# A change to a kernel

A Trainium2 kernel in Tile for eight cores. Each change is traced through the code before it is run; then its result is given, and at the end why.

## The inputs

From the reference program:

~~~python
D_MODEL = 1024
BATCH = 1
SEQ = 1024
DEPTH = 1
MIX_WIDTH = D_MODEL
CONV_WIDTH = MIX_WIDTH // 2
CONV_GROUPS = 8
CONV_K = 3
RET_WIDTH = MIX_WIDTH - CONV_WIDTH
RET_HEADS = 4
RET_HEAD_DIM = RET_WIDTH // RET_HEADS
RET_CHUNK = 128
ROPE_BASE = 10000.0
D_FF = 4 * D_MODEL
NORM_EPS = 1e-6
IN_COLS = 3 * CONV_WIDTH + 4 * RET_WIDTH
kernel_name = "hymba_conv_retention_hybrid"
_drawn_inputs = setup_float32
def setup_float32(seed: int = 0) -> dict:
    key = jax.random.key(0)
    ks = jax.random.split(key, 11)
    f32 = jnp.float32
    x = jax.random.normal(ks[0], (BATCH, SEQ, D_MODEL), f32)
    norm1_g = 1.0 + 0.05 * jax.random.normal(ks[1], (D_MODEL,), f32)
    w_in = jax.random.normal(ks[2], (D_MODEL, IN_COLS), f32) * D_MODEL ** -0.5
    conv_w = jax.random.normal(ks[3], (CONV_K, CONV_WIDTH), f32) * CONV_K ** -0.5
    conv_norm_g = 1.0 + 0.05 * jax.random.normal(ks[4], (CONV_WIDTH,), f32)
    ret_norm_g = 1.0 + 0.05 * jax.random.normal(ks[5], (RET_WIDTH,), f32)
    w_out = jax.random.normal(ks[6], (MIX_WIDTH, D_MODEL), f32) * MIX_WIDTH ** -0.5
    norm2_g = 1.0 + 0.05 * jax.random.normal(ks[7], (D_MODEL,), f32)
    w_up = jax.random.normal(ks[8], (D_MODEL, D_FF), f32) * D_MODEL ** -0.5
    w_down = jax.random.normal(ks[9], (D_FF, D_MODEL), f32) * D_FF ** -0.5
    final_norm_g = 1.0 + 0.05 * jax.random.normal(ks[10], (D_MODEL,), f32)
    return {"x": x, "norm1_g": norm1_g, "w_in": w_in, "conv_w": conv_w,
            "conv_norm_g": conv_norm_g, "ret_norm_g": ret_norm_g, "w_out": w_out,
            "norm2_g": norm2_g, "w_up": w_up, "w_down": w_down,
            "final_norm_g": final_norm_g}
def setup_float32(seed=0):
    import zlib
    import numpy as np
    out = dict(_drawn_inputs(seed))
    spreads = {}
    factors = {'ret_norm_g': 3.195, 'conv_norm_g': 2.812}
    for name, (base, spread) in spreads.items():
        noise = np.random.default_rng([zlib.crc32(name.encode()), seed]).standard_normal(out[name].shape)
        drawn = base * np.exp(spread * noise) if base else spread * noise
        out[name] = __import__('jax').numpy.asarray(drawn.astype(out[name].dtype))
    for name, factor in factors.items():
        out[name] = (out[name] * factor).astype(out[name].dtype)
    return out
def setup_inputs():
    return {k: jnp.asarray(v).astype(jnp.bfloat16) for k, v in setup_float32(0).items()}
~~~

## The kernel

This version passes the check below.

~~~python
import numpy as np
import ml_dtypes
from concourse import mybir, bass
from concourse.libnrt import PhysicalAddress, get_dma_mask_from_physical, logical_to_physical_core_id
from concourse.kernels.custom_comms.operand import DstId, remote_transfer
BF = mybir.dt.bfloat16
F32 = mybir.dt.float32
AF = mybir.ActivationFunctionType
ALU = mybir.AluOpType
ET = mybir.EngineType
EPS = 1e-6
def input_shard_spec():
    return {
        "x": (None, "hbm", None),
        "w_up": (None, "hbm"),
        "w_down": (None, "hbm"),
        "final_norm_g": ("hbm",),
    }
def _tables():
    bf = lambda a: np.ascontiguousarray(a.astype(np.float32)).astype(ml_dtypes.bfloat16)
    ident = np.eye(128)
    swap = np.zeros((128, 128))
    for j in range(128):
        swap[(j + 64) % 128, j] = 1.0
    ones = np.full((128, 128), 1.0 / 128)
    blk = np.kron(np.eye(2), np.full((64, 64), 1.0 / 64))
    cst = bf(np.concatenate([ident, swap, ones, blk], axis=1))
    inv = 1.0 / (10000.0 ** (np.arange(64) / 64.0))
    cs = np.zeros((2, 128, 1024))
    for half in range(2):
        ang = inv[:, None] * (np.arange(512) + 512 * half)[None, :]
        cs[half, :, :512] = np.concatenate([np.cos(ang)] * 2, axis=0)
        cs[half, :, 512:] = np.concatenate([-np.sin(ang), np.sin(ang)], axis=0)
    dec = np.zeros((4, 128, 1024))
    zeta = np.zeros((4, 128, 4), np.float32)
    r = np.arange(512)
    for h in range(4):
        lg = np.log(1.0 - 2.0 ** (-5.0 - h))
        f = r[None, :] - np.arange(128)[:, None]
        dec[h, :, :512] = np.where(f >= 0, np.exp(lg * np.maximum(f, 0)), 0.0) * 128 ** -0.5
        dec[h, :, 512:] = np.exp(lg * (r + 1.0))[None, :]
        zeta[h] = (np.exp(lg * (511.0 - r)) * 128 ** -0.5).reshape(4, 128).T
    return cst, bf(cs.reshape(256, 1024)), bf(dec.reshape(512, 1024)), zeta.reshape(512, 4)
def _phys(lg, arm):
    return logical_to_physical_core_id(lg, arm.node_id_4, trn_type="TRN2")
def _engines(arm, targets):
    base = arm.logical % 128 - arm.logical % 8
    me = arm.pa.phys
    phs = [_phys(base + t, arm) for t in targets]
    legal = [get_dma_mask_from_physical(me, p) for p in phs]
    per = 16 // len(targets)
    order = sorted(range(len(targets)), key=lambda i: bin(legal[i]).count("1"))
    taken, masks = 0, [0] * len(targets)
    narrow = 0
    for l in legal:
        if bin(l).count("1") < 16:
            narrow |= l
    for i in order:
        free = legal[i] & ~taken
        pick = [e for e in range(16) if free >> e & 1 and not narrow >> e & 1]
        pick += [e for e in range(16) if free >> e & 1 and narrow >> e & 1]
        if bin(legal[i]).count("1") < 16:
            pick = [e for e in range(16) if free >> e & 1]
        pick = pick[:per]
        masks[i] = sum(1 << e for e in pick)
        taken |= masks[i]
    return [(PhysicalAddress.from_phys(p), m) for p, m in zip(phs, masks)]
def _xfer(pa, mask, sem, src, dst):
    return remote_transfer(dst_ids=[DstId(rid=pa.rid, pnc=pa.pnc)], dma_engine_mask=mask,
                           remote_sem=sem.sem, src=src, dst=dst)
def kernel(tc, ins, outs):
    nc = tc.nc
    out = outs[0][0]
    x = ins["x"][0]
    cst_np, cs_np, dec_np, zeta_np = _tables()
    cst_d = nc.inline_tensor(cst_np, name="cst_d")
    cs_d = nc.inline_tensor(cs_np, name="cs_d")
    dec_d = nc.inline_tensor(dec_np, name="dec_d")
    zeta_d = nc.inline_tensor(zeta_np, name="zeta_d")
    PE, ACT, DVE, POOL, SP = nc.tensor, nc.scalar, nc.vector, nc.gpsimd, nc.sync
    SYNC = mybir.DependencyInfo(mybir.DependencyClass.Sync, mybir.DependencyReason.DATA)
    with tc.sbuf_pool(name="sb", bufs=1) as sb, tc.psum_pool(name="ps", bufs=8) as ps:
        def bank(name, dt=F32, w=512):
            return ps.tile([128, w], dt, name=name, tag="b")
        flow = []
        def bulk(out_, in_, depth=3, after=()):
            d = SP.dma_start(out=out_, in_=in_)
            if len(flow) >= depth:
                tc.add_manual_dep(d.ins, flow[-depth].ins.name, SYNC, reason="pace")
            for a in after:
                tc.add_manual_dep(d.ins, a.ins.name, SYNC, reason="pace")
            flow.append(d)
            return d
        xq = [sb.tile([128, 2, 1024], BF, name=f"xq{i}", tag="big4", bufs=4) for i in range(2)]
        xt = [xq[t // 2][:, t % 2, :] for t in range(4)]
        cst = sb.tile([128, 512], BF, name="cst")
        g1v = sb.tile([8, 128], BF, name="g1v")
        ACT.dma_start(out=cst[:, 0:128], in_=cst_d[:, 0:128])
        for t in range(2):
            SP.dma_start(out=xt[t], in_=x[128 * t:128 * t + 128, :])
        ACT.dma_start(out=g1v[:], in_=ins["norm1_g"][:].rearrange("(k p) -> k p", p=128))
        for t in range(2, 4):
            ACT.dma_start(out=xt[t], in_=x[128 * t:128 * t + 128, :])
        nc.scalar.preload_act_table_set("natural_log_exp_and_others")
        ident, swap, ones, blk = (cst[:, 128 * i:128 * i + 128] for i in range(4))
        sin = sb.tile([128, 128], BF, name="sin")
        halo = sb.tile([128, 2], BF, name="halo")
        YR = sb.tile([128, 8, 128], BF, name="YR")
        YC = sb.tile([128, 8, 128], BF, name="YC")
        xr = [sb.tile([128, 512], BF, name=f"xr{s}") for s in range(2)]
        u2P = sb.tile([128, 4, 256], BF, name="u2P")
        ss2P = sb.tile([128, 2], F32, name="ss2P")
        hP = [sb.tile([128, 4, 256], BF, name=f"hP{g}") for g in range(4)]
        PIECES = ((0, 0, 512), (1, 0, 256), (1, 256, 256))
        gat = [sb.tile([128, 8, w // 2 + 1], F32, name=f"gat{i}") for i, (_, _, w) in enumerate(PIECES)]
        warm = sb.tile([128, 512], BF, name="warm")
        DVE.memset(warm[:], 0.0)
        DVE.memset(sin[:], 0.0)
        DVE.memset(halo[:], 0.0)
        eps = sb.tile([128, 1], F32, name="eps")
        DVE.memset(eps[:], EPS)
        pid = SP.partition_id()
        half = SP.snap(pid % 2, min_val=0, max_val=1)
        head = SP.snap(pid // 2, min_val=0, max_val=3)
        hc = SP.snap(head * 128, min_val=0, max_val=384)
        win = ins["w_in"][:].rearrange("(k p) c -> p k c", p=128)
        wz = {}
        wpair = {}
        def load_w(nm, j):
            if nm in "kq":
                wpair["v" if nm == "k" else "g"] = w2 = sb.tile([128, 2, 8, 128], BF, name="wz_" + nm, tag="big4", bufs=4)
                wz[nm] = w2[:, 0]
            elif nm in wpair:
                wz[nm] = wpair[nm][:, 1]
            else:
                wz[nm] = sb.tile([128, 8, 128], BF, name="wz_" + nm)[:]
            bulk(wz[nm], win[:, :, bass.ds(hc + j * 512, 128)], depth=4)
        vec = sb.tile([9, 128], BF, name="vec")
        cs = sb.tile([128, 1024], BF, name="cs")
        dec = sb.tile([128, 1024], BF, name="dec")
        zeta = sb.tile([128, 4], F32, name="zeta")
        load_w("k", 4)
        bulk(cs[:], cs_d[bass.ds(half * 128, 128), :], depth=4)
        load_w("v", 5)
        SP.dma_start(out=cst[:, 128:512], in_=cst_d[:, 128:512])
        SP.dma_start(out=zeta[:], in_=zeta_d[bass.ds(hc, 128), :])
        load_w("q", 3)
        load_w("g", 6)
        bulk(dec[:], dec_d[bass.ds(hc, 128), :], depth=4)
        load_w("cc", 1)
        SP.dma_start(out=vec[0:4, :], in_=ins["norm2_g"][:].rearrange("(k p) -> k p", p=128)[bass.ds(half * 4, 4), :])
        SP.dma_start(out=vec[4:7, :], in_=ins["conv_w"][:, bass.ds(hc, 128)])
        SP.dma_start(out=vec[7:8, :], in_=ins["conv_norm_g"][:].rearrange("(a c) -> a c", a=1)[:, bass.ds(hc, 128)])
        SP.dma_start(out=vec[8:9, :], in_=ins["ret_norm_g"][:].rearrange("(a c) -> a c", a=1)[:, bass.ds(hc, 128)])
        load_w("ch", 2)
        load_w("cb", 0)
        wo = sb.tile([128, 8, 512], BF, name="wo")
        wov = ins["w_out"][:].rearrange("(k p) c -> p k c", p=128)
        for kk in (4, 0):
            bulk(wo[:, kk:kk + 4, :], wov[:, kk:kk + 4, bass.ds(half * 512, 512)], depth=2)
        gf = sb.tile([128, 512], BF, name="gf")
        with tc.collective(
            replica_groups=[list(range(8))], sems=14,
            shared_outs=[t[:] for t in (sin, halo, YR, YC, *xr, u2P, ss2P, *hP, *gat)],
        ) as cc:
            s_state, s_halo, s_yr, s_yc, s_x, s_u, s_ss = cc.sems[0:7]
            s_h, s_gat = cc.sems[7:11], cc.sems[11:14]
            def pair_send(src, dst, sem, first_only=False):
                for arm in tc.SwitchCoreId([ET.Pool], n=256):
                    me = arm.logical % 8
                    if first_only and me % 2:
                        cc.wait_inc(sem, 16, acquire=[dst])
                        continue
                    (pa, mask), = _engines(arm, [me ^ 1])
                    cc.remote_dma_fused([_xfer(pa, mask, sem, src, dst)])
                if not first_only:
                    cc.wait_inc(sem, 16, acquire=[dst])
            def spread(src, dst, sem):
                for arm in tc.SwitchCoreId([ET.Pool], n=256):
                    me = arm.logical % 8
                    cc.remote_dma_fused([
                        _xfer(pa, mask, sem, src[:, 128 * (t // 2):128 * (t // 2) + 128], dst[:, me, :])
                        for t, (pa, mask) in enumerate(_engines(arm, list(range(8))))])
                cc.wait_inc(sem, 16, acquire=[dst[:]])
            wp = bank("wp")
            for i in range(5):
                PE.matmul(wp[:], lhsT=warm[:, 0:128], rhs=warm[:], start=True, stop=True)
            gp = bank("gp", BF, 1024)
            PE.transpose(gp[:, 0:8], g1v[:], cst[0:8, 0:8])
            g1T = sb.tile([128, 8], F32, name="g1T")
            DVE.tensor_copy(g1T[:], gp[:, 0:8])
            identf = sb.tile([128, 128], F32, name="identf")
            DVE.tensor_copy(identf[:], ident)
            def rms_rstd(dst, ss, n, power=-0.5):
                t = sb.tile(list(ss.shape), F32, name="lnt", tag="lnt", bufs=4)
                ACT.activation(t[:], ss, AF.Ln, bias=eps[:], scale=1.0 / n)
                ACT.activation(dst, t[:], AF.Exp, scale=power)
            xT = sb.tile([128, 8, 512], BF, name="xT", tag="big8", bufs=1)
            ss1 = sb.tile([128, 4], F32, name="ss1")
            rs = sb.tile([128, 4], F32, name="rs")
            def square(t):
                junk = sb.tile([128, 1024], BF, name="junk", tag="t2", bufs=4)
                ACT.activation(junk[:], xt[t], AF.Square, accum_out=ss1[:, t:t + 1])
            for t in range(4):
                tp = bank("tp", BF, 1024)
                for k in range(8):
                    PE.transpose(tp[:, 128 * k:128 * k + 128], xt[t][:, 128 * k:128 * k + 128], ident)
                tv = tp[:].rearrange("p (k r) -> p k r", k=8)
                c = slice(128 * t, 128 * t + 128)
                if t < 3:
                    square(t)
                    n = 8
                else:
                    n = 5
                    for k in range(n, 8):
                        ACT.activation(xT[:, k, c], tv[:, k, :], AF.Copy, scale=g1T[:, k:k + 1])
                    square(t)
                DVE.tensor_tensor(xT[:, 0:n, c], tv[:, 0:n, :], g1T[:, 0:n].rearrange("p (k a) -> p k a", a=1).broadcast_to([128, n, 128]), ALU.mult)
            rms_rstd(rs[:], ss1[:], 1024)
            def z_tile(nm, parts=1):
                z = bank("z" + nm)
                w = 512 // parts
                for i in range(parts):
                    for k in range(8):
                        PE.matmul(z[:, w * i:w * i + w], lhsT=wz[nm][:, k, :], rhs=xT[:, k, w * i:w * i + w],
                                  start=(k == 0), stop=(k == 7))
                return z
            def rope(z, nm):
                zb = sb.tile([128, 512], BF, name="zb" + nm, tag="zb", bufs=2)
                ACT.copy(zb[:], z[:])
                def rotate():
                    sw = bank("sw" + nm)
                    PE.matmul(sw[:], lhsT=swap, rhs=zb[:], start=True, stop=True)
                    a = sb.tile([128, 512], BF, name="ra" + nm, tag="ra")
                    b = sb.tile([128, 512], BF, name="rb" + nm, tag="rb")
                    r = sb.tile([128, 512], BF, name="rr" + nm)
                    DVE.tensor_tensor(a[:], zb[:], csr[:, 0:512], ALU.mult)
                    DVE.tensor_tensor(b[:], sw[:], csr[:, 512:1024], ALU.mult)
                    DVE.tensor_tensor(r[:], a[:], b[:], ALU.add)
                    return r
                return rotate
            zk = z_tile("k", 2)
            rbp = bank("rbp")
            for t in range(4):
                PE.matmul(rbp[:, 128 * t:128 * t + 128], lhsT=rs[:, t:t + 1].broadcast_to([128, 128]), rhs=identf[:], start=True, stop=True)
            rsb = sb.tile([128, 512], F32, name="rsb")
            ACT.copy(rsb[:], rbp[:])
            rot_k = rope(zk, "k")
            csr = sb.tile([128, 1024], BF, name="csr", tag="t2", bufs=4)
            DVE.tensor_tensor(csr[:].rearrange("p (j r) -> p j r", j=2), cs[:].rearrange("p (j r) -> p j r", j=2),
                              rsb[:].rearrange("p (j r) -> p j r", j=1).broadcast_to([128, 2, 512]), ALU.mult)
            zv = bank("zv")
            for t in range(4):
                for k in range(8):
                    PE.matmul(zv[:, 128 * t:128 * t + 128], lhsT=xT[:, k, 128 * t:128 * t + 128], rhs=wz["v"][:, k, :],
                              start=(k == 0), stop=(k == 7))
            kr = rot_k()
            v = sb.tile([128, 4, 128], BF, name="v")
            for t in range(4):
                ACT.activation(v[:, t, :], zv[:, 128 * t:128 * t + 128], AF.Copy, scale=rs[:, t:t + 1])
            zq = z_tile("q")
            rot_q = rope(zq, "q")
            kt = bank("kt", BF, 1024)
            for t in range(4):
                PE.transpose(kt[:, 128 * t:128 * t + 128], kr[:, 128 * t:128 * t + 128], ident)
            kz = sb.tile([128, 4, 128], BF, name="kz")
            DVE.tensor_tensor(kz[:], kt[:, 0:512].rearrange("p (t d) -> p t d", t=4),
                              zeta[:].rearrange("p (t a) -> p t a", a=1).broadcast_to([128, 4, 128]), ALU.mult)
            rsb2 = sb.tile([128, 512], F32, name="rsb2")
            POOL.tensor_tensor(rsb2[:], rsb[:], rsb[:], ALU.mult)
            zg = z_tile("g")
            st = bank("st")
            for t in range(4):
                PE.matmul(st[:, 0:128], lhsT=kz[:, t, :], rhs=v[:, t, :], start=(t == 0), stop=(t == 3))
            sout = sb.tile([128, 128], BF, name="sout")
            ACT.copy(sout[:], st[:, 0:128])
            pair_send(sout[:], sin[:], s_state, first_only=True)
            qr = rot_q()
            for arm in tc.SwitchCoreId([ET.Pool], n=256):
                me = arm.logical % 8
                targets = [me, me ^ 1]
                cc.remote_dma_fused([
                    _xfer(pa, mask, s_x, xt[me // 2][:, 512 * (t % 2):512 * (t % 2) + 512], xr[me % 2][:])
                    for t, (pa, mask) in zip(targets, _engines(arm, targets))])
            cc.wait_inc(s_x, 16, acquire=[xr[0][:], xr[1][:]])
            f32t = lambda nm: sb.tile([128, 512], F32, name=nm, tag="f", bufs=5)
            zgs, ga, ge, gl, gd = f32t("zgs"), f32t("ga"), f32t("ge"), f32t("gl"), f32t("gd")
            DVE.tensor_tensor(zgs[:], zg[:], rsb[:], ALU.mult)
            ACT.activation(ga[:], zgs[:], AF.Abs)
            ACT.activation(ge[:], ga[:], AF.Exp, scale=-1.0)
            ACT.activation(gl[:], ge[:], AF.Ln, bias=1.0)
            zcc = z_tile("cc")
            vps = bank("vps", BF, 1024)
            PE.transpose(vps[:, 0:9], vec[:], cst[0:9, 0:9])
            vt = sb.tile([128, 9], F32, name="vt")
            DVE.tensor_copy(vt[:], vps[:, 0:9])
            sm = []
            for i in range(4):
                n = 512 - 128 * i
                sc = bank(f"sc{i}")
                PE.matmul(sc[:, 0:n], lhsT=kr[:, 128 * i:128 * i + 128], rhs=qr[:, 128 * i:512], start=True, stop=True)
                m = sb.tile([128, n], BF, name=f"sm{i}")
                DVE.tensor_tensor(m[:], sc[:, 0:n], dec[:, 0:n], ALU.mult)
                sm.append(m)
            qx = sb.tile([128, 512], BF, name="qx")
            DVE.tensor_tensor(qx[:], qr[:], dec[:, 512:1024], ALU.mult)
            DVE.scalar_tensor_tensor(gd[:], zgs[:], 0.0, gl[:], ALU.min, ALU.subtract)
            gs = sb.tile([128, 512], BF, name="gs")
            ACT.activation(gs[:], gd[:], AF.Exp)
            ccb = sb.tile([128, 512], F32, name="ccb")
            DVE.tensor_tensor(ccb[:], zcc[:], rsb2[:], ALU.mult)
            zch = z_tile("ch")
            o = bank("o")
            for i in range(4):
                PE.matmul(o[:, 128 * i:512], lhsT=v[:, i, :], rhs=sm[i][:], start=(i == 0), stop=False)
            PE.matmul(o[:], lhsT=sin[:], rhs=qx[:], start=False, stop=True)
            u = sb.tile([128, 514], BF, name="u")
            DVE.tensor_tensor(u[:, 2:514], zch[:], ccb[:], ALU.mult)
            uh = sb.tile([128, 2], BF, name="uh")
            DVE.tensor_copy(uh[:], u[:, 512:514])
            pair_send(uh[:], halo[:], s_halo, first_only=True)
            def group_rstd(dst, src, mat, nm, c0, w):
                sq = sb.tile([128, w], BF, name="sq" + nm, tag="sqg", bufs=2)
                ACT.activation(sq[:], src[:, c0:c0 + w], AF.Square)
                ms = bank("ms" + nm)
                PE.matmul(ms[:, 0:w], lhsT=mat, rhs=sq[:], start=True, stop=True)
                l = sb.tile([128, w], F32, name="l" + nm, tag="lg", bufs=2)
                ACT.activation(l[:], ms[:, 0:w], AF.Ln, bias=eps[:])
                ACT.activation(dst[:, c0:c0 + w], l[:], AF.Exp, scale=-0.5)
            zcb = [bank("zcb0"), bank("zcb1")]
            def conv_out(i):
                for k in range(8):
                    PE.matmul(zcb[i][:, 0:256], lhsT=wz["cb"][:, k, :], rhs=xT[:, k, 256 * i:256 * i + 256], start=(k == 0), stop=(k == 7))
            conv_out(0)
            rr = sb.tile([128, 512], BF, name="rr")
            group_rstd(rr, o, ones, "r", 0, 512)
            c1 = sb.tile([128, 512], F32, name="c1")
            c2 = sb.tile([128, 512], F32, name="c2")
            c3 = sb.tile([128, 512], F32, name="c3")
            w0, w1, w2 = vt[:, 4:5], vt[:, 5:6], vt[:, 6:7]
            DVE.tensor_scalar(c1[:], u[:, 2:514], w2, None, ALU.mult)
            def taps(a, b):
                DVE.scalar_tensor_tensor(c2[:, a:b], u[:, a + 1:b + 1], w1, c1[:, a:b], ALU.mult, ALU.add)
                DVE.scalar_tensor_tensor(c3[:, a:b], u[:, a:b], w0, c2[:, a:b], ALU.mult, ALU.add)
            taps(2, 512)
            DVE.tensor_copy(u[:, 0:2], halo[:])
            taps(0, 2)
            cr = sb.tile([128, 512], F32, name="cr")
            DVE.tensor_tensor(cr[:], c3[:], rsb[:], ALU.mult)
            sg = sb.tile([128, 512], BF, name="sg")
            DVE.tensor_tensor(sg[:], zgs[:], gs[:], ALU.mult)
            conv_out(1)
            yr0 = sb.tile([128, 512], BF, name="yr0")
            DVE.scalar_tensor_tensor(yr0[:], o[:], vt[:, 8:9], rr[:], ALU.mult, ALU.mult)
            yr = sb.tile([128, 512], BF, name="yr")
            DVE.tensor_tensor(yr[:], yr0[:], sg[:], ALU.mult)
            spread(yr, YR, s_yr)
            yc0 = sb.tile([128, 512], BF, name="yc0")
            rc = sb.tile([128, 512], BF, name="rc")
            yc = sb.tile([128, 512], BF, name="yc")
            for i in range(2):
                c = slice(256 * i, 256 * i + 256)
                DVE.tensor_tensor(yc0[:, c], zcb[i][:, 0:256], cr[:, c], ALU.mult)
                group_rstd(rc, yc0, blk, f"c{i}", 256 * i, 256)
                yc_i = DVE.scalar_tensor_tensor(yc[:, c], yc0[:, c], vt[:, 7:8], rc[:, c], ALU.mult, ALU.mult)
            spread(yc, YC, s_yc)
            wu = [sb.tile([128, 8, 512], BF, name=f"wu{g}", tag="big8" if g == 3 else f"wu{g}", bufs=1) for g in range(4)]
            wuv = ins["w_up"][:].rearrange("(k p) c -> p k c", p=128)
            wdv = ins["w_down"][:].rearrange("(f p) c -> p f c", p=128)
            wd = [sb.tile([128, 4, 512], BF, name=f"wd{i}", tag="big4" if i >= 4 else f"wd{i}", bufs=4 if i >= 4 else 1) for i in range(8)]
            def load_up(g, own, after=()):
                if own:
                    bulk(wu[g][:, 0:4, :], wuv[:, bass.ds(half * 4, 4), 512 * g:512 * g + 512], depth=2, after=after)
                else:
                    bulk(wu[g][:, 4:8, :], wuv[:, bass.ds(4 - half * 4, 4), 512 * g:512 * g + 512], depth=2, after=after)
            def load_down(i, after=()):
                off = half * 16 + 4 * i if i < 4 else 16 - half * 16 + 4 * (i - 4)
                bulk(wd[i][:], wdv[:, bass.ds(off, 4), :], depth=2, after=after)
            for own in (True, False):
                for g in range(2):
                    load_up(g, own)
            load_up(2, True, after=(yc_i,))
            load_up(2, False)
            load_up(3, True)
            load_up(3, False)
            for i in range(8):
                load_down(i)
            bulk(gf[:], ins["final_norm_g"][:].rearrange("(a c) -> a c", a=1).broadcast_to([128, 512]))
            po = [bank(f"po{i}") for i in range(4)]
            pc = lambda c: po[c][:, 0:256]
            for c in range(4):
                for h in range(4):
                    PE.matmul(pc(c), lhsT=wo[:, 4 + h, 128 * c:128 * c + 128], rhs=YR[:, 2 * h:2 * h + 2, :], start=(h == 0), stop=False)
                for s in range(2):
                    PE.matmul(pc(c)[:, 128 * s:128 * s + 128], lhsT=xr[s][:, 128 * c:128 * c + 128], rhs=ident, start=False, stop=False)
            hb = sb.tile([128, 4, 256], BF, name="hb")
            u2 = sb.tile([128, 4, 256], BF, name="u2")
            for c in range(4):
                for h in range(4):
                    PE.matmul(pc(c), lhsT=wo[:, h, 128 * c:128 * c + 128], rhs=YC[:, 2 * h:2 * h + 2, :], start=False, stop=(h == 3))
                DVE.tensor_scalar(u2[:, c, :], pc(c), vt[:, c:c + 1], None, ALU.mult)
                ACT.copy(hb[:, c, :], pc(c))
            pair_send(u2[:], u2P[:], s_u)
            hO = [sb.tile([128, 4, 256], BF, name=f"hO{g}", tag="t2", bufs=4) for g in range(4)]
            pu = {}
            def up(b, ks):
                if b not in pu:
                    pu[b] = bank("pu")
                for j in range(2):
                    f = 256 * (b % 2) + 128 * j
                    for k in ks:
                        PE.matmul(pu[b][:, 256 * j:256 * j + 256], lhsT=wu[b // 2][:, k, f:f + 128],
                                  rhs=(u2 if k < 4 else u2P)[:, k % 4, :], start=(k == 0 and j == 0), stop=(k == 7 and j == 1))
            def relu2(b):
                rl = sb.tile([128, 512], BF, name="rl", tag="rl", bufs=3)
                ACT.activation(rl[:], pu[b][:], AF.Relu)
                j = 2 * (b % 2)
                DVE.tensor_tensor(hO[b // 2][:, j:j + 2, :].rearrange("p j r -> p (j r)"), rl[:], rl[:], ALU.mult)
                if b % 2:
                    pair_send(hO[b // 2][:], hP[b // 2][:], s_h[b // 2])
            for b in range(4):
                up(b, range(4))
            hT = bank("hT", BF, 1024)
            for s in range(2):
                for c in range(4):
                    PE.transpose(hT[:, 512 * s + 128 * c:512 * s + 128 * c + 128], hb[:, c, 128 * s:128 * s + 128], ident)
            for b in range(4):
                up(b, range(4, 8))
                relu2(b)
            hres = sb.tile([128, 1024], BF, name="hres")
            DVE.tensor_copy(hres[:], hT[:])
            ss2 = sb.tile([128, 2], F32, name="ss2")
            for s in range(2):
                junk2 = sb.tile([128, 512], BF, name="junk2", tag="junk", bufs=2)
                ACT.activation(junk2[:], hres[:, 512 * s:512 * s + 512], AF.Square, accum_out=ss2[:, s:s + 1])
            pair_send(ss2[:], ss2P[:], s_ss)
            tot2 = sb.tile([128, 2], F32, name="tot2")
            DVE.tensor_tensor(tot2[:], ss2[:], ss2P[:], ALU.add)
            r2 = sb.tile([128, 2], F32, name="r2")
            rms_rstd(r2[:], tot2[:], 1024, power=-1.0)
            for b in range(4, 8):
                up(b, range(8))
                relu2(b)
            fin = [ET.Pool, ET.SP, ET.Activation, ET.DVE]
            def down(i):
                s, c0, w = PIECES[i]
                pd = bank("pd")
                for f in range(8):
                    src = hO[f] if f < 4 else hP[f - 4]
                    for j in range(4):
                        PE.matmul(pd[:, 0:w], lhsT=src[:, j, 128 * s:128 * s + 128], rhs=wd[f][:, j, c0:c0 + w],
                                  start=(f == 0 and j == 0), stop=(f == 7 and j == 3))
                hf = sb.tile([128, w], F32, name=f"hf{i}")
                DVE.scalar_tensor_tensor(hf[:], pd[:, 0:w], r2[:, s:s + 1], hres[:, 512 * s + c0:512 * s + c0 + w], ALU.mult, ALU.add)
                fo = gat[i][:, 0, :]
                junk3 = sb.tile([128, 512], BF, name="junk3", tag="junk", bufs=2)
                ACT.activation(junk3[:, 0:w], hf[:], AF.Square, accum_out=fo[:, w // 2:])
                DVE.tensor_tensor(fo[:, 0:w // 2].bitcast(BF), hf[:], gf[:, c0:c0 + w], ALU.mult)
                for arm in tc.SwitchCoreId([ET.Pool], n=256):
                    me = arm.logical % 8
                    if me == 0:
                        cc.wait_inc(s_gat[i], 56, acquire=[gat[i][:, 1:8, :]])
                        continue
                    (pa, mask), = _engines(arm, [0])
                    e = [q for q in range(16) if mask >> q & 1][:8]
                    cc.remote_dma_fused([_xfer(pa, sum(1 << q for q in e), s_gat[i], fo, gat[i][:, me, :])])
            def finish(s, ids):
                have = [gat[i] for i in ids]
                w = PIECES[ids[0]][2]
                for arm in tc.SwitchCoreId(fin, n=256):
                    if arm.logical % 8:
                        continue
                    t4 = sb.tile([128, 4], F32, name="t4", tag="t4", bufs=2)
                    for j, g in enumerate(have):
                        sums = g[:, :, w // 2:].rearrange("p (r m) a -> p r (m a)", m=2)
                        if j == 0:
                            DVE.tensor_tensor(t4[:], sums[:, :, 0], sums[:, :, 1], ALU.add)
                        else:
                            for m in range(2):
                                DVE.tensor_tensor(t4[:], t4[:], sums[:, :, m], ALU.add)
                    r4 = sb.tile([128, 4], F32, name="r4", tag="r4", bufs=2)
                    rms_rstd(r4[:], t4[:], 1024)
                    for p in range(4):
                        ft = sb.tile([128, 2, 512], BF, name="ft", tag="f", bufs=5)
                        for j, g in enumerate(have):
                            DVE.tensor_scalar(ft[:, :, w * j:w * j + w] if len(have) > 1 else ft[:],
                                              g[:, 2 * p:2 * p + 2, 0:w // 2].bitcast(BF), r4[:, p:p + 1], None, ALU.mult)
                        SP.dma_start(out=out[512 * s + 128 * p:512 * s + 128 * p + 128, :].rearrange("r (m c) -> r m c", m=2), in_=ft[:])
            down(0)
            down(1)
            finish(0, (0,))
            down(2)
            finish(1, (1, 2))
~~~

## The check

Each version is built for the chip and then run in the instruction-level simulator with its race detector on. The run must end, and the outputs must be finite and agree with the reference within bounds. A version can fail by a data race, a semaphore race, a deadlock, NaN or inf, wrong values, a read of memory that it has not written, or a refusal by the build. The simulator fills memory that was never written with NaN and refuses most reads of bytes that still belong to an earlier tile. Tile gives a tile its slot at its first write; tiles of one tag take their slots in the order in which the code first writes them, while other ready work may be reordered; a deadlock over slots is found when the kernel is built. The race detector takes semaphore waits and drains, with what follows from them, as order. Queue order serves between TensorE's matmuls and transposes, except in the row-tile case below; on another engine it does not order a compute instruction's write after an earlier compute instruction's read, whatever the distance. It also counts as data races, when nothing orders them, two engines on one PSUM bank and 32-partition quadrant, reads included; two matmuls from different row tiles of one tiling mode into one bank and quadrant; and two Pool instructions in which different Q7 cores both read or both write the same 16 partitions, the cores being counted from each operand's start partition. A wait on an engine's compute instruction covers its earlier compute instructions. Most reads of SBUF or PSUM bytes last written under another tensor's name are refused, padding included.

## Change 1, to the kernel above

~~~diff
--- before.py
+++ after.py
@@ -31,16 +31,17 @@
         ang = inv[:, None] * (np.arange(512) + 512 * half)[None, :]
         cs[half, :, :512] = np.concatenate([np.cos(ang)] * 2, axis=0)
         cs[half, :, 512:] = np.concatenate([-np.sin(ang), np.sin(ang)], axis=0)
-    dec = np.zeros((4, 128, 1024))
-    zeta = np.zeros((4, 128, 4), np.float32)
+    dec = np.zeros((4, 128, 640))
+    zeta = np.zeros((4, 128, 5), np.float32)
     r = np.arange(512)
     for h in range(4):
         lg = np.log(1.0 - 2.0 ** (-5.0 - h))
-        f = r[None, :] - np.arange(128)[:, None]
-        dec[h, :, :512] = np.where(f >= 0, np.exp(lg * np.maximum(f, 0)), 0.0) * 128 ** -0.5
-        dec[h, :, 512:] = np.exp(lg * (r + 1.0))[None, :]
-        zeta[h] = (np.exp(lg * (511.0 - r)) * 128 ** -0.5).reshape(4, 128).T
-    return cst, bf(cs.reshape(256, 1024)), bf(dec.reshape(512, 1024)), zeta.reshape(512, 4)
+        f = r[None, :128] - np.arange(128)[:, None]
+        dec[h, :, :128] = np.where(f >= 0, np.exp(lg * np.maximum(f, 0)), 0.0) * 128 ** -0.5
+        dec[h, :, 128:] = np.exp(lg * (r - 511.0))[None, :]
+        zeta[h, :, :4] = (np.exp(lg * (511.0 - r)) * 128 ** -0.5).reshape(4, 128).T
+        zeta[h, :, 4] = np.exp(lg * 512.0)
+    return cst, bf(cs.reshape(256, 1024)), bf(dec.reshape(512, 640)), zeta.reshape(512, 5)
 def _phys(lg, arm):
     return logical_to_physical_core_id(lg, arm.node_id_4, trn_type="TRN2")
 def _engines(arm, targets):
@@ -95,10 +96,10 @@
         xt = [xq[t // 2][:, t % 2, :] for t in range(4)]
         cst = sb.tile([128, 512], BF, name="cst")
         g1v = sb.tile([8, 128], BF, name="g1v")
-        ACT.dma_start(out=cst[:, 0:128], in_=cst_d[:, 0:128])
         for t in range(2):
             SP.dma_start(out=xt[t], in_=x[128 * t:128 * t + 128, :])
         ACT.dma_start(out=g1v[:], in_=ins["norm1_g"][:].rearrange("(k p) -> k p", p=128))
+        ACT.dma_start(out=cst[:, 0:128], in_=cst_d[:, 0:128])
         for t in range(2, 4):
             ACT.dma_start(out=xt[t], in_=x[128 * t:128 * t + 128, :])
         nc.scalar.preload_act_table_set("natural_log_exp_and_others")
@@ -111,7 +112,7 @@
         u2P = sb.tile([128, 4, 256], BF, name="u2P")
         ss2P = sb.tile([128, 2], F32, name="ss2P")
         hP = [sb.tile([128, 4, 256], BF, name=f"hP{g}") for g in range(4)]
-        PIECES = ((0, 0, 512), (1, 0, 256), (1, 256, 256))
+        PIECES = ((0, 0, 512), (1, 0, 384), (1, 384, 128))
         gat = [sb.tile([128, 8, w // 2 + 1], F32, name=f"gat{i}") for i, (_, _, w) in enumerate(PIECES)]
         warm = sb.tile([128, 512], BF, name="warm")
         DVE.memset(warm[:], 0.0)
@@ -137,11 +138,11 @@
             bulk(wz[nm], win[:, :, bass.ds(hc + j * 512, 128)], depth=4)
         vec = sb.tile([9, 128], BF, name="vec")
         cs = sb.tile([128, 1024], BF, name="cs")
-        dec = sb.tile([128, 1024], BF, name="dec")
-        zeta = sb.tile([128, 4], F32, name="zeta")
+        dec = sb.tile([128, 640], BF, name="dec")
+        zeta = sb.tile([128, 5], F32, name="zeta")
         load_w("k", 4)
+        load_w("v", 5)
         bulk(cs[:], cs_d[bass.ds(half * 128, 128), :], depth=4)
-        load_w("v", 5)
         SP.dma_start(out=cst[:, 128:512], in_=cst_d[:, 128:512])
         SP.dma_start(out=zeta[:], in_=zeta_d[bass.ds(hc, 128), :])
         load_w("q", 3)
@@ -183,7 +184,7 @@
                         for t, (pa, mask) in enumerate(_engines(arm, list(range(8))))])
                 cc.wait_inc(sem, 16, acquire=[dst[:]])
             wp = bank("wp")
-            for i in range(5):
+            for i in range(6):
                 PE.matmul(wp[:], lhsT=warm[:, 0:128], rhs=warm[:], start=True, stop=True)
             gp = bank("gp", BF, 1024)
             PE.transpose(gp[:, 0:8], g1v[:], cst[0:8, 0:8])
@@ -198,24 +199,25 @@
             xT = sb.tile([128, 8, 512], BF, name="xT", tag="big8", bufs=1)
             ss1 = sb.tile([128, 4], F32, name="ss1")
             rs = sb.tile([128, 4], F32, name="rs")
-            def square(t):
+            def square(t, eng):
                 junk = sb.tile([128, 1024], BF, name="junk", tag="t2", bufs=4)
-                ACT.activation(junk[:], xt[t], AF.Square, accum_out=ss1[:, t:t + 1])
+                if eng is ACT:
+                    ACT.activation(junk[:], xt[t], AF.Square, accum_out=ss1[:, t:t + 1])
+                else:
+                    DVE.tensor_tensor_reduce(junk[:], xt[t], xt[t], 1.0, 0.0, ALU.mult, ALU.add, accum_out=ss1[:, t:t + 1])
+            square(0, ACT)
             for t in range(4):
                 tp = bank("tp", BF, 1024)
                 for k in range(8):
                     PE.transpose(tp[:, 128 * k:128 * k + 128], xt[t][:, 128 * k:128 * k + 128], ident)
                 tv = tp[:].rearrange("p (k r) -> p k r", k=8)
                 c = slice(128 * t, 128 * t + 128)
-                if t < 3:
-                    square(t)
-                    n = 8
-                else:
-                    n = 5
-                    for k in range(n, 8):
-                        ACT.activation(xT[:, k, c], tv[:, k, :], AF.Copy, scale=g1T[:, k:k + 1])
-                    square(t)
+                n = 5
                 DVE.tensor_tensor(xT[:, 0:n, c], tv[:, 0:n, :], g1T[:, 0:n].rearrange("p (k a) -> p k a", a=1).broadcast_to([128, n, 128]), ALU.mult)
+                for k in range(n, 8):
+                    ACT.activation(xT[:, k, c], tv[:, k, :], AF.Copy, scale=g1T[:, k:k + 1])
+            for t in range(1, 4):
+                square(t, ACT if t < 3 else DVE)
             rms_rstd(rs[:], ss1[:], 1024)
             def z_tile(nm, parts=1):
                 z = bank("z" + nm)
@@ -234,7 +236,7 @@
                     a = sb.tile([128, 512], BF, name="ra" + nm, tag="ra")
                     b = sb.tile([128, 512], BF, name="rb" + nm, tag="rb")
                     r = sb.tile([128, 512], BF, name="rr" + nm)
-                    DVE.tensor_tensor(a[:], zb[:], csr[:, 0:512], ALU.mult)
+                    (DVE if nm == "k" else POOL).tensor_tensor(a[:], zb[:], csr[:, 0:512], ALU.mult)
                     DVE.tensor_tensor(b[:], sw[:], csr[:, 512:1024], ALU.mult)
                     DVE.tensor_tensor(r[:], a[:], b[:], ALU.add)
                     return r
@@ -265,15 +267,18 @@
                 PE.transpose(kt[:, 128 * t:128 * t + 128], kr[:, 128 * t:128 * t + 128], ident)
             kz = sb.tile([128, 4, 128], BF, name="kz")
             DVE.tensor_tensor(kz[:], kt[:, 0:512].rearrange("p (t d) -> p t d", t=4),
-                              zeta[:].rearrange("p (t a) -> p t a", a=1).broadcast_to([128, 4, 128]), ALU.mult)
+                              zeta[:, 0:4].rearrange("p (t a) -> p t a", a=1).broadcast_to([128, 4, 128]), ALU.mult)
             rsb2 = sb.tile([128, 512], F32, name="rsb2")
             POOL.tensor_tensor(rsb2[:], rsb[:], rsb[:], ALU.mult)
             zg = z_tile("g")
             st = bank("st")
-            for t in range(4):
-                PE.matmul(st[:, 0:128], lhsT=kz[:, t, :], rhs=v[:, t, :], start=(t == 0), stop=(t == 3))
+            for i in (3, 0, 1, 2):
+                for t in range(i + 1):
+                    PE.matmul(st[:, 128 * i:128 * i + 128], lhsT=kz[:, t, :], rhs=v[:, t, :], start=(t == 0), stop=(t == i))
             sout = sb.tile([128, 128], BF, name="sout")
-            ACT.copy(sout[:], st[:, 0:128])
+            ACT.activation(sout[:], st[:, 384:512], AF.Copy, scale=zeta[:, 4:5])
+            sc_in = sb.tile([128, 3, 128], BF, name="sc_in")
+            ACT.copy(sc_in[:].rearrange("p t e -> p (t e)"), st[:, 0:384])
             pair_send(sout[:], sin[:], s_state, first_only=True)
             qr = rot_q()
             for arm in tc.SwitchCoreId([ET.Pool], n=256):
@@ -294,26 +299,27 @@
             PE.transpose(vps[:, 0:9], vec[:], cst[0:9, 0:9])
             vt = sb.tile([128, 9], F32, name="vt")
             DVE.tensor_copy(vt[:], vps[:, 0:9])
-            sm = []
+            sc = bank("sc")
             for i in range(4):
-                n = 512 - 128 * i
-                sc = bank(f"sc{i}")
-                PE.matmul(sc[:, 0:n], lhsT=kr[:, 128 * i:128 * i + 128], rhs=qr[:, 128 * i:512], start=True, stop=True)
-                m = sb.tile([128, n], BF, name=f"sm{i}")
-                DVE.tensor_tensor(m[:], sc[:, 0:n], dec[:, 0:n], ALU.mult)
-                sm.append(m)
-            qx = sb.tile([128, 512], BF, name="qx")
-            DVE.tensor_tensor(qx[:], qr[:], dec[:, 512:1024], ALU.mult)
-            DVE.scalar_tensor_tensor(gd[:], zgs[:], 0.0, gl[:], ALU.min, ALU.subtract)
+                PE.matmul(sc[:, 128 * i:128 * i + 128], lhsT=kr[:, 128 * i:128 * i + 128], rhs=qr[:, 128 * i:128 * i + 128], start=True, stop=True)
+            sm = sb.tile([128, 4, 128], BF, name="sm")
+            DVE.tensor_tensor(sm[:], sc[:].rearrange("p (t r) -> p t r", t=4),
+                              dec[:, 0:128].rearrange("p (a r) -> p a r", a=1).broadcast_to([128, 4, 128]), ALU.mult)
+            qy = sb.tile([128, 512], BF, name="qy")
+            POOL.tensor_tensor(qy[:], qr[:], dec[:, 128:640], ALU.mult)
+            POOL.scalar_tensor_tensor(gd[:], zgs[:], 0.0, gl[:], ALU.min, ALU.subtract)
             gs = sb.tile([128, 512], BF, name="gs")
             ACT.activation(gs[:], gd[:], AF.Exp)
             ccb = sb.tile([128, 512], F32, name="ccb")
             DVE.tensor_tensor(ccb[:], zcc[:], rsb2[:], ALU.mult)
             zch = z_tile("ch")
             o = bank("o")
+            PE.matmul(o[:], lhsT=sin[:], rhs=qy[:], start=True, stop=False)
             for i in range(4):
-                PE.matmul(o[:, 128 * i:512], lhsT=v[:, i, :], rhs=sm[i][:], start=(i == 0), stop=False)
-            PE.matmul(o[:], lhsT=sin[:], rhs=qx[:], start=False, stop=True)
+                c = slice(128 * i, 128 * i + 128)
+                if i:
+                    PE.matmul(o[:, c], lhsT=sc_in[:, i - 1, :], rhs=qy[:, c], start=False, stop=False)
+                PE.matmul(o[:, c], lhsT=v[:, i, :], rhs=sm[:, i, :], start=False, stop=(i == 3))
             u = sb.tile([128, 514], BF, name="u")
             DVE.tensor_tensor(u[:, 2:514], zch[:], ccb[:], ALU.mult)
             uh = sb.tile([128, 2], BF, name="uh")
@@ -327,10 +333,12 @@
                 l = sb.tile([128, w], F32, name="l" + nm, tag="lg", bufs=2)
                 ACT.activation(l[:], ms[:, 0:w], AF.Ln, bias=eps[:])
                 ACT.activation(dst[:, c0:c0 + w], l[:], AF.Exp, scale=-0.5)
-            zcb = [bank("zcb0"), bank("zcb1")]
+            CB = ((0, 256), (256, 128), (384, 128))
+            zcb = [bank(f"zcb{i}") for i in range(3)]
             def conv_out(i):
+                c0, w = CB[i]
                 for k in range(8):
-                    PE.matmul(zcb[i][:, 0:256], lhsT=wz["cb"][:, k, :], rhs=xT[:, k, 256 * i:256 * i + 256], start=(k == 0), stop=(k == 7))
+                    PE.matmul(zcb[i][:, 0:w], lhsT=wz["cb"][:, k, :], rhs=xT[:, k, c0:c0 + w], start=(k == 0), stop=(k == 7))
             conv_out(0)
             rr = sb.tile([128, 512], BF, name="rr")
             group_rstd(rr, o, ones, "r", 0, 512)
@@ -338,7 +346,7 @@
             c2 = sb.tile([128, 512], F32, name="c2")
             c3 = sb.tile([128, 512], F32, name="c3")
             w0, w1, w2 = vt[:, 4:5], vt[:, 5:6], vt[:, 6:7]
-            DVE.tensor_scalar(c1[:], u[:, 2:514], w2, None, ALU.mult)
+            ACT.activation(c1[:], u[:, 2:514], AF.Copy, scale=w2)
             def taps(a, b):
                 DVE.scalar_tensor_tensor(c2[:, a:b], u[:, a + 1:b + 1], w1, c1[:, a:b], ALU.mult, ALU.add)
                 DVE.scalar_tensor_tensor(c3[:, a:b], u[:, a:b], w0, c2[:, a:b], ALU.mult, ALU.add)
@@ -350,6 +358,7 @@
             sg = sb.tile([128, 512], BF, name="sg")
             DVE.tensor_tensor(sg[:], zgs[:], gs[:], ALU.mult)
             conv_out(1)
+            conv_out(2)
             yr0 = sb.tile([128, 512], BF, name="yr0")
             DVE.scalar_tensor_tensor(yr0[:], o[:], vt[:, 8:9], rr[:], ALU.mult, ALU.mult)
             yr = sb.tile([128, 512], BF, name="yr")
@@ -358,10 +367,10 @@
             yc0 = sb.tile([128, 512], BF, name="yc0")
             rc = sb.tile([128, 512], BF, name="rc")
             yc = sb.tile([128, 512], BF, name="yc")
-            for i in range(2):
-                c = slice(256 * i, 256 * i + 256)
-                DVE.tensor_tensor(yc0[:, c], zcb[i][:, 0:256], cr[:, c], ALU.mult)
-                group_rstd(rc, yc0, blk, f"c{i}", 256 * i, 256)
+            for i, (c0, w) in enumerate(CB):
+                c = slice(c0, c0 + w)
+                DVE.tensor_tensor(yc0[:, c], zcb[i][:, 0:w], cr[:, c], ALU.mult)
+                group_rstd(rc, yc0, blk, f"c{i}", c0, w)
                 yc_i = DVE.scalar_tensor_tensor(yc[:, c], yc0[:, c], vt[:, 7:8], rc[:, c], ALU.mult, ALU.mult)
             spread(yc, YC, s_yc)
             wu = [sb.tile([128, 8, 512], BF, name=f"wu{g}", tag="big8" if g == 3 else f"wu{g}", bufs=1) for g in range(4)]
@@ -465,14 +474,12 @@
                     e = [q for q in range(16) if mask >> q & 1][:8]
                     cc.remote_dma_fused([_xfer(pa, sum(1 << q for q in e), s_gat[i], fo, gat[i][:, me, :])])
             def finish(s, ids):
-                have = [gat[i] for i in ids]
-                w = PIECES[ids[0]][2]
                 for arm in tc.SwitchCoreId(fin, n=256):
                     if arm.logical % 8:
                         continue
                     t4 = sb.tile([128, 4], F32, name="t4", tag="t4", bufs=2)
-                    for j, g in enumerate(have):
-                        sums = g[:, :, w // 2:].rearrange("p (r m) a -> p r (m a)", m=2)
+                    for j, i in enumerate(ids):
+                        sums = gat[i][:, :, PIECES[i][2] // 2:].rearrange("p (r m) a -> p r (m a)", m=2)
                         if j == 0:
                             DVE.tensor_tensor(t4[:], sums[:, :, 0], sums[:, :, 1], ALU.add)
                         else:
@@ -482,10 +489,13 @@
                     rms_rstd(r4[:], t4[:], 1024)
                     for p in range(4):
                         ft = sb.tile([128, 2, 512], BF, name="ft", tag="f", bufs=5)
-                        for j, g in enumerate(have):
-                            DVE.tensor_scalar(ft[:, :, w * j:w * j + w] if len(have) > 1 else ft[:],
-                                              g[:, 2 * p:2 * p + 2, 0:w // 2].bitcast(BF), r4[:, p:p + 1], None, ALU.mult)
-                        SP.dma_start(out=out[512 * s + 128 * p:512 * s + 128 * p + 128, :].rearrange("r (m c) -> r m c", m=2), in_=ft[:])
+                        for m in ((0, 1), (1, 2)) if p == 0 else ((0, 2),):
+                            for i in ids:
+                                _, c0, w = PIECES[i]
+                                DVE.tensor_scalar(ft[:, m[0]:m[1], c0:c0 + w], gat[i][:, 2 * p + m[0]:2 * p + m[1], 0:w // 2].bitcast(BF),
+                                                  r4[:, p:p + 1], None, ALU.mult)
+                            SP.dma_start(out=out[512 * s + 128 * p:512 * s + 128 * p + 128, 512 * m[0]:512 * m[1]].rearrange("r (m c) -> r m c", c=512),
+                                         in_=ft[:, m[0]:m[1], :])
             down(0)
             down(1)
             finish(0, (0,))
~~~

### Trace

1. The hunks in order:
- `_tables`: `dec` becomes [4,128,640], `zeta` becomes [4,128,5], with new exponents.
- Loads: ACT queues `g1v` ahead of `cst[:, 0:128]`; `load_w("v", 5)` moves ahead of `cs`.
- `PIECES`: widths 512, 384, 128, so the `gat` shapes change.
- `dec` and `zeta` tiles follow their tables; six warm matmuls.
- Squares: `square(t, eng)`, the last on DVE by `tensor_tensor_reduce`; every `xT` is split DVE 0:5, ACT 5:8.
- `rope`: `a` for q on POOL.
- `st`: four prefix groups in one bank; `sout` scaled; new `sc_in`.
- Scores: one bank `sc`, one `sm`, `qy` and `gd` on POOL; `o` accumulates in a new order.
- Conv: three `zcb` banks; `c1` on ACT.
- `finish`: per-piece columns, and two stores for p = 0.

2. Is the decay algebra kept? For key j, `zeta` gives exp(lg(511-j))·128^-0.5, and `qy` gives exp(lg(r-511)). Their product is exp(lg(r-j)) with the scale, which is the wanted weight within a half. Across halves `sout` is multiplied by `zeta[:, 4:5]` = exp(512·lg), so the weight is exp(lg(r+512-j)). The old pair, exp(lg(r+1)) and exp(lg(511-j)), gave the same. For h = 0, lg = -0.0317: `qy` peaks near 1.1e7 and `kz` shrinks near 1e-7, both normal bf16 numbers. Rounding is relative, so the large factors cost no extra digits. The algebra holds.

3. Are the chunk indices right? `st` group i sums t = 0..i into columns 128i. Group 3 is the whole half, read as `st[:, 384:512]`; groups 0..2 fill `sc_in`. For i = 1, `o` uses `sc_in[:, 0, :]`, chunk 0; for i = 3, `sc_in[:, 2, :]`, chunks 0..2. For i = 0 none is added. The diagonal score tile is [key, query], masked by f = r - p, so future keys get zero. Every key counts once.

4. Can `start` in the shared banks destroy sums? The Trainium skill's PSUM page says that a `first_mm` matmul clears the bits of the whole bank but not the data. Groups in `st` run 3, 0, 1, 2, each finished before the next starts; no later matmul adds to a finished one. `sc` has four single-matmul groups, likewise safe. In `o`, the only `start=True` is the 512-column `sin` matmul, which sets every column's bit; all seven later matmuls are flagged False and add. No partial sum is lost.

5. Does ACT read `st` while PE writes? Both copies follow the whole loop in the code, and Tile's dependencies serialize two engines on one bank. For `tp`, DVE reads 0:5 and ACT 5:8 of one bank; two reads also collide, but the same bank tracking serializes them. Output slices of `xT` are disjoint.

6. The squares: `junk` tiles 0..3 take the four `t2` slots; `csr` is fifth and needs one released. No junk has a later reader, so its release follows its one writer. The DVE form reads `xt[3]` twice from SBUF, both from partition 0, and accumulates into F32 `ss1[:, 3:4]`; ACT fills columns 0..2 and `rms_rstd` depends on both engines. The operands suit VectorE. The Trainium skill does not give this builder's argument order; 1.0, 0.0, mult, add with an accumulator output yields sum of squares under the natural reading.

7. Are the new POOL operands legal? `a` uses `zb` and `csr`, `qy` uses `qr` and `dec`, `gd` uses `zgs` and `gl`: all SBUF. No PSUM is touched; `b`, reading `sw`, stays on DVE. All start at partition 0, so each Q7 core keeps to its own 16 partitions. Whether Pool takes `scalar_tensor_tensor` is not stated by the Trainium skill, and nothing printed refuses it. This remains a small doubt.

8. Can POOL work behind a wait form a cycle? An odd core waits on `s_state`, then can run `a` for q. The even core's `sout` needs k and v only, so it arrives regardless. The `s_x` send uses only `xt`; both cores send before waiting. `qy` and `gd` may follow that wait. Halo needs `u` from `zch` and `ccb`, with `rsb2` queued earlier on POOL. `spread` comes later on all cores. No wait needs an increment behind its own peer's blocked work.

9. Bank slots: near conv, `o`, `zcb0`, `msr`, `zcb1`, `zcb2` can be live, five of eight, and `msc0` makes six. Each earlier one has a reader not depending on a later bank: `o` by `yr0`, `zcb` by `yc0` from `cr`. Even the third `ms` fits after releases. `sc` replaces four banks, easing pressure. `CB` covers 0..256, 256..384, 384..512 without gaps; `sqg` and `lg` rotate over two slots sized to 512 columns.

10. Loads and `c1`: `load_w("v")` still follows `load_w("k")`, which creates `wpair["v"]`. `dec_d` has 640 columns and `zeta_d` five, matching their tiles. `c1` by ACT Copy with `scale=w2` reads `u[:, 2:514]`; the later copy writes only `u[:, 0:2]`, so the two do not overlap.

11. Gather: `gat` rows are 257, 193 and 65 words, 515 in total as before. Row 0 receives w//2 words of bf16 plus the sum at index w//2. Eight engines from seven cores give 56, the wait's value. Rows 1..7 are acquired whole. In `finish(1, (1, 2))`, piece 1 fills columns 0..384 and piece 2 fills 384..512; `t4` adds two sums first, then two more. For p = 0, m = (0,1) then (1,2): the store slices `out` columns 0:512, then 512:1024, with c = 512. For p = 3, rows 6:8 give both halves. Each `ft` part is fully written before its store.

12. Space falls: `dec` loses 768 bytes and `sm` 1536, while `sc_in` adds 768.

13. The forecast is a pass. The riskiest access is accumulation in `o`, closed by `PE.matmul(o[:], lhsT=sin[:], rhs=qy[:], start=True, stop=False)`, which sets all columns. Left over are the builder's acceptance of `tensor_tensor_reduce` and the Pool `scalar_tensor_tensor`.

Verdict before the run: it passes the check (chance of passing: 80 in 100).

### Result

The version was refused by the build.

~~~text
ValueError: I-916: Engine Pool is invalid for TensorScalarPtr instruction. Must be DVE. A scalar_tensor_tensor runs only on the Vector engine (DVE), and the compiler refuses the program. Use nc.vector.scalar_tensor_tensor
~~~

## Trying a fix

Step 7 named this doubt: whether Pool takes `scalar_tensor_tensor`. The message settles it: I-916 refuses engine Pool for the TensorScalarPtr instruction, which must be on DVE. The only such Pool call printed is the one that writes `gd`; the two Pool `tensor_tensor` calls are another instruction, and this `scalar_tensor_tensor` has to return to DVE.

~~~diff
--- before.py
+++ after.py
@@ -308,5 +308,5 @@
             qy = sb.tile([128, 512], BF, name="qy")
             POOL.tensor_tensor(qy[:], qr[:], dec[:, 128:640], ALU.mult)
-            POOL.scalar_tensor_tensor(gd[:], zgs[:], 0.0, gl[:], ALU.min, ALU.subtract)
+            DVE.scalar_tensor_tensor(gd[:], zgs[:], 0.0, gl[:], ALU.min, ALU.subtract)
             gs = sb.tile([128, 512], BF, name="gs")
             ACT.activation(gs[:], gd[:], AF.Exp)
~~~

The `gd` line is again the one that passed before the change, with the same operands, all at partition 0, and it adds no tile and no wait. The refusal goes. What the build stopped short of may now show: `tensor_tensor_reduce` with its positional arguments on DVE, the rest of the change's build, and the bf16 values of `qy` and `sc_in`. The decay algebra and the `start` flags look sound, so a pass is more likely than not. Chance of passing: 66 in 100.

The patched version passed the check.

The run confirms that the refusal came from the `gd` line alone. It also shows that the rest of change 1, `tensor_tensor_reduce` included, builds and passes together; no hunk was tested alone, and the patched version was not run on a chip. The patch cures the fault and gives up only the move of `gd` to Pool. The cause's "the two Pool `tensor_tensor` calls" is a miscount: there are three, for `rsb2`, q's `a` and `qy`.

## Why change 1 failed

The rule that decides the case is one of engine and instruction form: the fused `scalar_tensor_tensor` belongs to the Vector engine alone. It comes from the build's message. Shapes, values and order play no part. Before the change this call was on DVE, like those of `taps`, `yr0`, `yc_i` and `hf`, and that kept it legal.

On a chip. The build refuses this version, so no program exists and nothing reaches a chip.

The trace in hindsight. Step 7 found the right place but left the question open. It checked memory and partitions, then called the engine question "a small doubt" without support, and step 13 carried it only as left over. The printed code gave a hint, not proof: every `scalar_tensor_tensor` of the kernel before the change runs on DVE, while its one POOL compute call is a plain `tensor_tensor`.

Step 8 is wrong about the waits, though its conclusion stands: `cc.wait_inc` here only declares a coming count and holds no engine, so `a`, `qy` and `gd` are not behind it on Pool; later accesses to the buffers in `acquire` wait.

Step 2's figure near 1e-7 leaves out the factor 128^-0.5: the smallest `zeta` factor for h = 0 is near 8e-9, which is still a normal bf16 number. Step 9 says that the reader `yr0` of `o` does not depend on a later bank. It does: `yr0` reads `rr`, which comes from `msr`, a bank written after `o`. With eight slots this does no harm, and the patched version builds.

The doubt on `tensor_tensor_reduce` did not materialise: the patched version keeps that call and passes.

To carry over. When a change moves an instruction to Pool, check that this instruction form runs there at all, besides its operands' memory: `scalar_tensor_tensor` is DVE only, while `tensor_tensor` with `ALU.mult` on SBUF operands, as in this kernel, is accepted.
